# Attention value products issued every second round, with a four-slot transposed-probability buffer and a smaller scratch for squares

A Trainium2 kernel in raw Bass, reviewed for correctness before it was run.

## The reference

~~~python
import jax, jax.numpy as jnp
from jax import lax
import numpy as np
D_MODEL = 1024
BATCH = 1
SEQ = 256
DEPTH = 2
CHUNK = 64
Q_BLOCK = 128
RMS_EPS = 1e-6
ROPE_THETA = 10000.0
NEG_INF = -1e30
A_HEADS = 16
A_KV_HEADS = 2
A_GROUP = A_HEADS // A_KV_HEADS
A_HEAD_DIM = 64
A_WINDOW = 128
A_WIN_CHUNKS = A_WINDOW // CHUNK
B_HEADS = 8
B_Q_LORA = 384
B_KV_LORA = 256
B_NOPE = 64
B_ROPE = 32
B_V = 64
B_QK = B_NOPE + B_ROPE
D_FF = 4 * D_MODEL
IN_SPLITS = (A_HEADS * A_HEAD_DIM, A_KV_HEADS * A_HEAD_DIM, A_KV_HEADS * A_HEAD_DIM,
             B_Q_LORA, B_KV_LORA + B_ROPE, D_MODEL, D_MODEL)
IN_COLS = sum(IN_SPLITS)
IN_OFFSETS = tuple(int(v) for v in np.cumsum(IN_SPLITS)[:-1])
kernel_name = "hybrid_swa_sink_mla_gated_encoder"
def rms_norm(x, g):
    xf = x.astype(jnp.float32)
    y = xf * lax.rsqrt(jnp.mean(xf * xf, axis=-1, keepdims=True) + RMS_EPS)
    return (y * g.astype(jnp.float32)).astype(x.dtype)
def rope_angles(positions, dim):
    inv_freq = ROPE_THETA ** (-jnp.arange(0, dim, 2, dtype=jnp.float32) / dim)
    ang = positions.astype(jnp.float32)[..., None] * inv_freq
    return jnp.cos(ang), jnp.sin(ang)
def apply_rope(x, cos, sin):
    c = cos[:, :, None, :]
    s = sin[:, :, None, :]
    xf = x.astype(jnp.float32)
    x1, x2 = jnp.split(xf, 2, axis=-1)
    return jnp.concatenate([x1 * c - x2 * s, x2 * c + x1 * s], axis=-1).astype(x.dtype)
def swa_sink_attention(q, k, v, sinks):
    B, S = q.shape[:2]
    n_chunks = S // CHUNK
    qc = q.reshape(B, n_chunks, CHUNK, A_KV_HEADS, A_GROUP, A_HEAD_DIM)
    def band(t):
        tc = t.reshape(B, n_chunks, CHUNK, A_KV_HEADS, A_HEAD_DIM)
        tp = jnp.pad(tc, ((0, 0), (A_WIN_CHUNKS - 1, 0), (0, 0), (0, 0), (0, 0)))
        return jnp.concatenate([tp[:, j:j + n_chunks] for j in range(A_WIN_CHUNKS)], axis=2)
    kb = band(k)
    vb = band(v)
    key_chunk = (jnp.arange(n_chunks)[:, None] - (A_WIN_CHUNKS - 1)
                 + jnp.repeat(jnp.arange(A_WIN_CHUNKS), CHUNK)[None, :])
    valid = key_chunk >= 0
    scale = A_HEAD_DIM ** -0.5
    s = jnp.einsum('bcqkgd,bcskd->bckgqs', qc, kb).astype(jnp.float32) * scale
    s = jnp.where(valid[None, :, None, None, None, :], s, NEG_INF)
    sink = sinks.astype(jnp.float32).reshape(A_KV_HEADS, A_GROUP)[None, None, :, :, None, None]
    logits = jnp.concatenate([s, jnp.broadcast_to(sink, s.shape[:-1] + (1,))], axis=-1)
    p = jax.nn.softmax(logits, axis=-1)[..., :-1].astype(v.dtype)
    o = jnp.einsum('bckgqs,bcskd->bcqkgd', p, vb)
    return o.reshape(B, S, A_HEADS * A_HEAD_DIM)
def mla_attention(q, k, v):
    B, S = q.shape[:2]
    n_blocks = S // Q_BLOCK
    qb = q.reshape(B, n_blocks, Q_BLOCK, B_HEADS, B_QK).transpose(1, 0, 2, 3, 4)
    key_chunk = jnp.arange(S) // CHUNK
    scale = B_QK ** -0.5
    def block(args):
        qi, i = args
        s = jnp.einsum('bqhd,bkhd->bhqk', qi, k).astype(jnp.float32) * scale
        q_chunk = (i * Q_BLOCK + jnp.arange(Q_BLOCK)) // CHUNK
        mask = key_chunk[None, :] <= q_chunk[:, None]
        s = jnp.where(mask[None, None], s, NEG_INF)
        p = jax.nn.softmax(s, axis=-1).astype(v.dtype)
        return jnp.einsum('bhqk,bkhd->bqhd', p, v)
    o = lax.map(block, (qb, jnp.arange(n_blocks)))
    return o.transpose(1, 0, 2, 3, 4).reshape(B, S, B_HEADS * B_V)
def hybrid_layer(x, cos_a, sin_a, cos_b, sin_b, g_mix_pre, g_mix_post, g_mlp_pre, g_mlp_post,
                 w_in, b_gate, sinks, q_norm, kv_norm, w_uq, w_ukv, w_oa, w_ob, w_out,
                 w_mlp_in, w_mlp_out):
    B, S = x.shape[:2]
    u = rms_norm(x, g_mix_pre)
    proj = u @ w_in
    qa, ka, va, cq, ckv, ga, gb = jnp.split(proj, IN_OFFSETS, axis=-1)
    qa = apply_rope(qa.reshape(B, S, A_HEADS, A_HEAD_DIM), cos_a, sin_a)
    ka = apply_rope(ka.reshape(B, S, A_KV_HEADS, A_HEAD_DIM), cos_a, sin_a)
    va = va.reshape(B, S, A_KV_HEADS, A_HEAD_DIM)
    y_a = swa_sink_attention(qa, ka, va, sinks)
    cq = rms_norm(cq, q_norm)
    qb = (cq @ w_uq).reshape(B, S, B_HEADS, B_QK)
    q_nope, q_pe = jnp.split(qb, [B_NOPE], axis=-1)
    qb = jnp.concatenate([q_nope, apply_rope(q_pe, cos_b, sin_b)], axis=-1)
    c_kv, k_pe = jnp.split(ckv, [B_KV_LORA], axis=-1)
    c_kv = rms_norm(c_kv, kv_norm)
    kv = (c_kv @ w_ukv).reshape(B, S, B_HEADS, B_NOPE + B_V)
    k_nope, vb = jnp.split(kv, [B_NOPE], axis=-1)
    k_pe = apply_rope(k_pe[:, :, None, :], cos_b, sin_b)
    kb = jnp.concatenate([k_nope, jnp.broadcast_to(k_pe, (B, S, B_HEADS, B_ROPE))], axis=-1)
    y_b = mla_attention(qb, kb, vb)
    gate_a = jax.nn.sigmoid(ga + b_gate[0])
    gate_b = jax.nn.sigmoid(gb + b_gate[1])
    mixed = gate_a * (y_a @ w_oa) + gate_b * (y_b @ w_ob)
    x = x + rms_norm(mixed @ w_out, g_mix_post)
    h = rms_norm(x, g_mlp_pre)
    h = jnp.square(jax.nn.relu(h @ w_mlp_in)) @ w_mlp_out
    return x + rms_norm(h, g_mlp_post)
def setup_inputs(seed: int = 0) -> dict:
    key = jax.random.key(seed)
    ks = jax.random.split(key, 24)
    def w(k, shape, fan_in):
        return jax.random.normal(k, shape, jnp.float32) * fan_in ** -0.5
    def gain(k, n):
        return 1.0 + 0.05 * jax.random.normal(k, (DEPTH, n), jnp.float32)
    x = jax.random.normal(ks[0], (BATCH, SEQ, D_MODEL), jnp.float32)
    positions = jnp.broadcast_to(jnp.arange(SEQ, dtype=jnp.int32)[None, :], (BATCH, SEQ))
    return {
        "x": x,
        "positions": positions,
        "g_mix_pre": gain(ks[1], D_MODEL),
        "g_mix_post": gain(ks[2], D_MODEL),
        "g_mlp_pre": gain(ks[3], D_MODEL),
        "g_mlp_post": gain(ks[4], D_MODEL),
        "w_in": w(ks[5], (DEPTH, D_MODEL, IN_COLS), D_MODEL),
        "b_gate": 0.1 * jax.random.normal(ks[6], (DEPTH, 2, D_MODEL), jnp.float32),
        "sinks": 0.5 * jax.random.normal(ks[7], (DEPTH, A_HEADS), jnp.float32),
        "q_norm": gain(ks[8], B_Q_LORA),
        "kv_norm": gain(ks[9], B_KV_LORA),
        "w_uq": w(ks[10], (DEPTH, B_Q_LORA, B_HEADS * B_QK), B_Q_LORA),
        "w_ukv": w(ks[11], (DEPTH, B_KV_LORA, B_HEADS * (B_NOPE + B_V)), B_KV_LORA),
        "w_oa": w(ks[12], (DEPTH, A_HEADS * A_HEAD_DIM, D_MODEL), A_HEADS * A_HEAD_DIM),
        "w_ob": w(ks[13], (DEPTH, B_HEADS * B_V, D_MODEL), B_HEADS * B_V),
        "w_out": w(ks[14], (DEPTH, D_MODEL, D_MODEL), D_MODEL),
        "w_mlp_in": w(ks[15], (DEPTH, D_MODEL, D_FF), D_MODEL),
        "w_mlp_out": w(ks[16], (DEPTH, D_FF, D_MODEL), D_FF),
    }
def reference(x, positions, g_mix_pre, g_mix_post, g_mlp_pre, g_mlp_post, w_in, b_gate, sinks,
              q_norm, kv_norm, w_uq, w_ukv, w_oa, w_ob, w_out, w_mlp_in, w_mlp_out):
    cos_a, sin_a = rope_angles(positions, A_HEAD_DIM)
    cos_b, sin_b = rope_angles(positions, B_ROPE)
    for l in range(DEPTH):
        x = hybrid_layer(x, cos_a, sin_a, cos_b, sin_b,
                         g_mix_pre[l], g_mix_post[l], g_mlp_pre[l], g_mlp_post[l],
                         w_in[l], b_gate[l], sinks[l], q_norm[l], kv_norm[l],
                         w_uq[l], w_ukv[l], w_oa[l], w_ob[l], w_out[l],
                         w_mlp_in[l], w_mlp_out[l])
    return x
_drawn_inputs = setup_inputs
def setup_inputs(seed=0):
    import zlib
    import numpy as np
    out = dict(_drawn_inputs(seed))
    spreads = {}
    factors = {'sinks': 8.0}
    for name, (base, spread) in spreads.items():
        noise = np.random.default_rng([zlib.crc32(name.encode()), seed]).standard_normal(out[name].shape)
        drawn = base * np.exp(spread * noise) if base else spread * noise
        out[name] = __import__('jax').numpy.asarray(drawn.astype(out[name].dtype))
    for name, factor in factors.items():
        out[name] = (out[name] * factor).astype(out[name].dtype)
    return out
~~~

## The kernel before

This version passed the check below.

Parts that the change does not touch are left out, as marked.

~~~python
from contextlib import ExitStack
import concourse.bass as bass
import numpy as np
from concourse import mybir
F32 = mybir.dt.float32
F32R = mybir.dt.float32r
I32 = mybir.dt.int32
BF16 = mybir.dt.bfloat16
ALU = mybir.AluOpType
ACT = mybir.ActivationFunctionType
AX = mybir.AxisListType.X
P = 128
D = 1024
SEQ = 256
DEPTH = 2
CHUNK = 64
TT = SEQ // P
KD = D // P
EPS = 1e-6
THETA = 10000.0
NEG = -1e30
AH, AKV, AD = 16, 2, 64
AG = AH // AKV
BH, BQL, BKL, BN, BR, BV = 8, 384, 256, 64, 32, 64
BQK = BN + BR
DFF = 4 * D
COL = 512
KQ, KV = BQL // P, BKL // P
C_Q, C_KV, C_CQ = 0, AH * AD, AH * AD + 2 * AKV * AD
C_CKV = C_CQ + BQL
C_GATE = C_CKV + BKL + BR
SCALE_A = AD ** -0.5
SCALE_B = BQK ** -0.5
NCHUNK = SEQ // CHUNK
BK = BQK + NCHUNK
NPAIR = AG // 2
NGAIN = KD + KD + KQ + KV
G_PRE, G_MLP, G_QN, G_KVN = 0, KD, 2 * KD, 2 * KD + KQ
GAINS = ((G_PRE, KD), (G_MLP, KD), (G_QN, KQ), (G_KVN, KV))
LOADS = (
# ... lines 41 to 44 left out
NL = len(LOADS)
NP = 2 * NL
RAW = 4
RING = 4
MJ = DFF // COL
L_MLP = 32
L_LOOP = L_MLP + 6
LOOP_J = MJ - 3
# ... lines 53 to 55 left out
    return upto, sum(KQ if LOADS[m][0] in ("uqp", "uqn") else 1 for m in range(n % RAW, NL, RAW))
def piece_rows(p):
    nk = LOADS[p // 2][1]
    cut = (nk + 1) // 2
    return (0, cut) if p % 2 == 0 else (cut, nk)
QUANTA = ([("A", 1, 0, 0, NPAIR), ("A", 0, 0, 0, 8), ("A", 1, 1, NPAIR, NPAIR)]
          + [("A", c, g, NPAIR * g, NPAIR) for g in range(AKV) for c in (2, 3)]
          + [("B", 0, 0, h, 4) for h in (0, 4)] + [("B", 1, 0, h, 2) for h in (0, 2, 4, 6)])
NQ = len(QUANTA)
NA = sum(q[0] == "A" for q in QUANTA)
CONST_STEPS = 10
NROUND = 10
P_STEP = 28
YLAST = [1, 2, 4, 6, 8, 12]
NY = len(YLAST)
def quanta_of(r):
    return [i for i in (2 * r - 1, 2 * r) if 0 <= i < NQ]
def fill_order():
    out = [("x", t, h) for t in range(TT) for h in range(2)]
    out += [("cq", 0), ("cq", 1), ("angles",), ("ckv",), ("kA",), ("kpe",), ("qpe",)]
    for r in range(NROUND):
        out += [("P", i) for i in quanta_of(r - 1)]
    out += [("mix", c, t) for c in range(2) for t in range(TT)]
    out += [("xm", t, h) for t in range(TT) for h in range(2)]
    out += [("h", t) for t in range(TT)]
    return out
FILLS = fill_order()
NF = len(FILLS)
FILL = {name: i for i, name in enumerate(FILLS)}
HI_KINDS = ("x", "cq", "ckv", "mix", "xm", "h")
HI_FILL = {name: i for i, name in enumerate(f for f in FILLS if f[0] in HI_KINDS)}
NHI = len(HI_FILL)
assert NF % 2 == 0
PROJ = {n: i for i, n in enumerate(("kv", "uqp", "uqn", "ukv0", "ukv1"))}
POOL_ROPED = {n: i for i, n in enumerate(("kA", "kpe", "qB"))}
GATED = {n: i for i, n in enumerate(("g0", "g1", "g2", "g3", "oa0", "ob0", "oa1", "ob1"))}
SUMS = {n: i for i, n in enumerate((s, t) for s in ("x", "cq", "ckv", "mixpost", "xm", "mlppost") for t in range(TT))}
NSUM = len(SUMS)
SUM_PARTS = [(n, h) for n in SUMS for h in range(2 if n[0] in ("mixpost", "mlppost") else 1)]
NPART = len(SUM_PARTS)
WIDTH = {"x": D, "cq": BQL, "ckv": BKL, "mixpost": D, "xm": D, "mlppost": D}
# ... lines 97 to 109 left out
def build(nc, x_d, pos_d, g_mix_pre, g_mix_post, g_mlp_pre, g_mlp_post, w_in, b_gate, sinks_d, q_norm,
          kv_norm, w_uq, w_ukv, w_oa, w_ob, w_out, w_mlp_in, w_mlp_out, out_d):
    ctx = ExitStack()
    with ctx:
        def sb(name, shape, dt=F32):
            return ctx.enter_context(nc.sbuf_tensor(name, shape, dt))
        def sem(name):
            return ctx.enter_context(nc.semaphore(name))
        raw = sb("raw", [P, RAW, 4 * COL])
        w_hi = sb("w_hi", [P, RING, 2 * COL], F32R)
        w_lo = sb("w_lo", [P, RING, 2 * COL], F32R)
        s1_both = sb("s1_both", [P, 2, KD, SEQ], F32R)
        s1_hi, s1_lo = s1_both[:, 0], s1_both[:, 1]
        s2_hi = sb("s2_hi", [P, KD, SEQ], F32R)
        s2_lo = sb("s2_lo", [P, KD, SEQ], F32R)
        yb_hi = sb("yb_hi", [P, 4, SEQ], F32R)
        yb_lo = sb("yb_lo", [P, 4, SEQ], F32R)
        x = sb("x", [P, TT, D])
        tok = sb("tok", [P, TT, D])
        gate_a = sb("gate_a", [P, TT, D])
        gate_b = sb("gate_b", [P, TT, D])
        relu_h = sb("relu_h", [P, TT, COL])
        latent = sb("latent", [P, TT, BQL + BKL + BR])
        k_a = tok[:, 1, COL:D].rearrange("p (t g c) -> p t g c", t=TT, g=AKV)
        turned_cs = tok[:, 0, COL:D].rearrange("p (a n) -> p a n", a=2)
        v_ends = sb("v_ends", [P, NCHUNK - 1, AKV, AD])
        v_first = sb("v_first", [P, AKV, 2 * AD])
        v_b = sb("v_b", [P, TT, BH * BV])
        qT_a = sb("qT_a", [P, AKV, NCHUNK, 2, NPAIR // 2, 2 * CHUNK])
        kT_a = sb("kT_a", [P, 2, AKV, SEQ])
        qT_b = sb("qT_b", [BK, BH, SEQ])
        kT_b = sb("kT_b", [BK, BH, SEQ])
        probs = sb("probs", [P, 2, COL])
        probsT = sb("probsT", [P, 2, COL])
        neg_m = sb("neg_m", [P, TT * (AH + BH)])
        row_max = sb("row_max", [P, TT * (AH + BH)])
        row_sum = sb("row_sum", [P, TT * (AH + BH)])
        sink_e = sb("sink_e", [P, TT * AH])
        denom = sb("denom", [P, TT * (AH + BH)])
        neg_sink = sb("neg_sink", [P, AKV * NPAIR])
        sink_in = sb("sink_in", [P, AH])
        bias_g = sb("bias_g", [P, 2 * D])
        post_g = sb("post_g", [P, 2, D])
        squares = sb("squares", [P, 2, D], BF16)
        sums = sb("sums", [P, 2, NSUM])
        var = sb("var", [P, NSUM])
        rstd = sb("rstd", [P, NSUM])
        norm_k = sb("norm_k", [P, 3, 1])
        rstd2 = sb("rstd2", [P, TT])
        rstd2_mean = sb("rstd2_mean", [P, TT])
        gain_rows, gain_rest = post_g[0:DEPTH * KD, 0, 0:P], post_g[0:DEPTH * (NGAIN - KD), 1, 0:P]
        gain_all = sb("gain_all", [P, DEPTH + 1, NGAIN])
        gain = sb("gain", [P, NGAIN])
        ident = sb("ident", [P, P])
        pos_i = sb("pos_i", [P, TT], I32)
        pos_f = sb("pos_f", [P, TT])
        freq = sb("freq", [P, AD // 2])
        ang = sb("ang", [P, TT, AD // 2])
        turns = sb("turns", [P, TT, AD // 2])
        cost = sb("cost", [P, TT, AD // 2])
        sint = sb("sint", [P, TT, 2, AD // 2])
        acc = [ctx.enter_context(nc.psum_tensor(f"acc{i}", [P, COL], F32)) for i in range(4)]
        sc = [ctx.enter_context(nc.psum_tensor(f"sc{i}", [P, COL], F32)) for i in range(2)]
        tp = [ctx.enter_context(nc.psum_tensor(f"tp{i}", [P, COL], F32)) for i in range(2)]
# ... lines 174 to 200 left out
        y_hi = sem("y_hi")
        pv_done = sem("pv_done")
        y_out = sem("y_out")
        gated_out = sem("gated_out")
        tanh_done = sem("tanh_done")
# ... lines 206 to 250 left out
        def stationary(name):
# ... lines 252 to 257 left out
            if kind == "y":
                yi = name[1]
                if yi < 4:
                    return s2_hi, s2_lo, 4 * (yi % 2), 4, yi // 2
                return yb_hi, yb_lo, 0, 4, yi - 4
            if kind == "mix":
                return s1_hi, s1_lo, 4 * name[1], 4, name[2]
            if kind == "h":
                return s2_hi, s2_lo, 0, 4, name[1]
        def bank(name):
            return tp[FILL[name] % 2]
        def bank_done(name):
            return tp_done[FILL[name] % 2]
        def bank_turn(pos, name):
# ... lines 272 to 282 left out
        def first_of_y(i):
            return next(y for y in range(NY) if i <= YLAST[y])
        def rope(eng, steps, scratch, q, heads, half, t, stride):
            n = 2 * heads * half
# ... lines 287 to 380 left out
        def _(pool):
# ... lines 382 to 429 left out
            def sink_terms(pos, i):
                kind, t, gr, h, n = QUANTA[i]
                c = q_col(i)
                pool.wait_ge(neg_max, pos.count(NQ, i + 1))
                g.tensor_tensor(sink_e[:, c:c + n], neg_m[:, c:c + n], neg_sink[:, h:h + n],
                                ALU.subtract).then_inc(sink_arg, 1)
                pool.wait_ge(probs_ready, pos.count(NQ, i + 1))
                pool.wait_ge(sink_exp, pos.count(NA, i + 1))
                g.tensor_tensor(denom[:, c:c + n], row_sum[:, c:c + n], sink_e[:, c:c + n], ALU.add)\
                    .then_inc(denom_ready, 1)
            def scale_probs(pos, i):
                n, w = quantum_shape(i)
                c = q_col(i)
                pool.wait_ge(denom_inverse, pos.count(NQ, i + 1))
                view = probs[:, i % 2, :].rearrange("p (a w) -> p a w", a=n)
                g.tensor_tensor(view, view, denom[:, c:c + n].unsqueeze(2).to_broadcast([P, n, w]),
                                ALU.mult).then_inc(probs_scaled, 1)
            origin = steps.n
            for l in range(DEPTH):
# ... lines 449 to 490 left out
                for t in range(TT):
# ... lines 492 to 494 left out
                    pool.wait_ge(pool_roped, pos.count(6, 2 * POOL_ROPED["qB"] + t + 1))
                pool.wait_ge(bank_done(("kpe",)), bank_turn(pos, ("kpe",)))
                g.tensor_copy(kT_b[BN:BQK, 1:BH, :], kT_b[BN:BQK, 0:1, :].to_broadcast([BR, BH - 1, SEQ]))\
                    .then_inc(k_pe_spread, 1)
                pool.wait_ge(k_pe_spread, pos.count(1, 1))
                for i in range(NQ):
                    if i < NA:
                        sink_terms(pos, i)
# ... lines 503 to 520 left out
        def _(act):
# ... lines 522 to 546 left out
            def turned_hi(pos, name):
                act.wait_ge(tp_full, pos.count(NF, FILL[name] + 1))
                b, kind = bank(name), name[0]
                if kind == "ckv":
                    for t in range(TT):
# ... lines 552 to 567 left out
            def turned_copy(pos, name):
                act.wait_ge(tp_full, pos.count(NF, FILL[name] + 1))
                b = bank(name)
                if name[0] == "angles":
                    ins = s.copy(turned_cs, b[:, :].rearrange("p (a n) -> p a n", a=2))
# ... lines 573 to 577 left out
                elif name[0] == "kpe":
                    ins = s.copy(kT_b[BN:BQK, 0, :], b[0:BR, 0:SEQ])
                else:
                    for i in range(4):
                        ins = s.copy(qT_b[BN:BQK, i::4, :], b[i * BR:(i + 1) * BR, :].rearrange("p (h n) -> p h n", h=2))
                ins.then_inc(bank_done(name), 1)
            def nope_copy(dst, h0, src):
                for odd in range(2):
                    ins = s.copy(dst[0:BN, h0 + odd:h0 + 4:2, :],
                                 src[odd * BN:(odd + 1) * BN, :].rearrange("p (h n) -> p h n", h=2))
                ins.then_inc(proj_out, 1)
            def y_high(pos, yi):
                act.wait_ge(pv_done, pos.count(NQ, YLAST[yi] + 1))
                h, _, k0, nk, t = stationary(("y", yi))
                s.copy(h[:, k0:k0 + nk, t * P:(t + 1) * P], acc[2 + yi % 2][:, :].rearrange("p (k n) -> p k n", k=nk))\
                    .then_inc(y_hi, 1)
            def sum_squares(name, part, src):
                c = SUMS[name]
                scale = rstd2_mean[:, name[1]:name[1] + 1] if name[0] == "mlppost" else WIDTH[name[0]] ** -0.5
                return s.activation(squares[:, name[1], part * COL:part * COL + src.free_size()], src, ACT.Square,
                                    scale=scale, accum_out=sums[:, part, c:c + 1])
            def sum_x(pos, name, at):
                act.wait_ge(x_loaded[name[1]], 16)
                act.wait_ge(x_ready[name[1]], pos.count(4, at))
                sum_squares(name, 0, x[:, name[1], :]).then_inc(sums_ready, 1)
            def rs(name):
                c = SUMS[name]
                return rstd[:, c:c + 1]
            def wait_rstd(pos, name):
                act.wait_ge(rstd_ready, pos.count(NSUM, SUMS[name] + 1))
            def used(pos, p, per_j=8):
                act.wait_ge(piece_used, pos.count(NP, RING + p + 1, per_j))
            def post_sums(pos, name, p, between=None):
                t = name[1]
                for c in range(2):
                    if t == 0:
                        act.wait_ge(tile0_done, pos.count(4, (0 if name[0] == "mixpost" else 2) + c + 1))
# ... lines 615 to 635 left out
            def exps(pos, i):
                kind, t, g, h, n = QUANTA[i]
                n, w = quantum_shape(i)
                c = q_col(i)
                act.wait_ge(neg_max, pos.count(NQ, i + 1))
                if i >= 2:
                    act.wait_ge(tp_full, pos.count(NF, FILL[("P", i - 2)] + 1))
# ... lines 643 to 648 left out
            for l in range(DEPTH):
# ... lines 650 to 705 left out
                for c, p in ((0, 25), (1, 27)):
                    hi(pos, p + 3 - c)
                    used(pos, p)
                    nope_copy(kT_b, 4 * c, acc[2 * c])
                    for t in range(TT):
                        ins = s.copy(v_b[:, t, 4 * c * BV:4 * (c + 1) * BV], acc[2 * c + 1][:, t * 4 * BV:(t + 1) * 4 * BV])
                    ins.then_inc(proj_out, 1)
                for r in range(NROUND):
                    for i in (2 * r - 1, 2 * r):
                        if 0 <= i < NQ:
                            exps(pos, i)
                        if 0 <= i < NA:
                            c, n = q_col(i), QUANTA[i][4]
                            act.wait_ge(sink_arg, pos.count(NA, i + 1))
                            s.activation(sink_e[:, c:c + n], sink_e[:, c:c + n], ACT.Exp).then_inc(sink_exp, 1)
                        if i % 2 == 1:
                            for yi in range(NY):
                                if YLAST[yi] in quanta_of(r - 2):
                                    y_high(pos, yi)
                            hi(pos, P_STEP + 3 + 2 * r)
                    if r % 2 == 0 and 0 < r <= 8:
                        c = r // 2 - 1
                        gt = gate_a if c < 2 else gate_b
                        for t in range(TT):
                            act.wait_ge(gated_out, pos.count(16, 2 * c + t + 1))
                            v = gt[:, t, (c % 2) * COL:(c % 2 + 1) * COL]
                            s.activation(v, v, ACT.Tanh, scale=0.5).then_inc(tanh_done, 1)
                    hi(pos, P_STEP + 4 + 2 * r)
                p = P_STEP + 2 * NROUND
                hi(pos, p + 4)
                hi(pos, 55 + 1)
                turned_hi(pos, ("mix", 0, 0))
                turned_hi(pos, ("mix", 0, 1))
                hi(pos, 57 + 3)
                turned_hi(pos, ("mix", 1, 0))
# ... lines 741 to 794 left out
        def _(dve):
# ... lines 796 to 841 left out
            def turned_lo(pos, name):
                dve.wait_ge(tp_hi, pos.count(NHI, HI_FILL[name] + 1))
                b, kind = bank(name), name[0]
                if kind == "ckv":
                    for t in range(TT):
                        for k in range(KV):
                            i = 2 * t + k
                            ins = v.scalar_tensor_tensor(
                                out=s2_lo[:, KQ + k, t * P:(t + 1) * P], in0=b[:, i * P:(i + 1) * P],
                                scalar=gain[:, G_KVN + k:G_KVN + k + 1],
                                in1=s2_hi[:, KQ + k, t * P:(t + 1) * P].bitcast(F32), op0=ALU.mult, op1=ALU.subtract)
                    ins.then_inc(bank_done(name), 1)
                    return
                h, low, k0, nk, t = stationary(name)
# ... lines 856 to 859 left out
                if kind == "mix":
                    v.scalar_tensor_tensor(out=dst, in0=src, scalar=0.5, in1=hiv, op0=ALU.mult,
                                           op1=ALU.subtract).then_inc(bank_done(name), 1)
                elif col is None:
                    v.tensor_tensor(dst, src, hiv, ALU.subtract).then_inc(bank_done(name), 1)
                else:
                    for k in range(nk):
                        ins = v.scalar_tensor_tensor(out=dst[:, k, :], in0=src[:, k, :],
                                                     scalar=gain[:, col + k:col + k + 1], in1=hiv[:, k, :],
                                                     op0=ALU.mult, op1=ALU.subtract)
                    ins.then_inc(bank_done(name), 1)
            def h_lo_of(pos, j, k0):
                for b in range(2):
                    dve.wait_ge(h_hi, pos.count(TT * (MJ - 1), TT * (j - 1) + b + 1, TT))
                    kk = slice(k0 + 2 * b, k0 + 2 * b + 2)
                    v.tensor_tensor(s2_lo[:, kk, :], bank_of_h(tok, b), s2_hi[:, kk, :].bitcast(F32), ALU.subtract)\
                        .then_inc(h_split, 1)
            def sum_h(pos, j, p):
                dve.wait_ge(piece_used, pos.count(NP, RING + p + 1, 8))
                for b in range(2):
                    dve.wait_ge(h_ready, pos.count(TT * MJ, TT * (j - 1) + b + 1, TT))
                    for f in range(2):
                        bank = h_banks[2 * b + f]
                        ins = v.tensor_reduce(relu_h[:, b, f * SEQ:(f + 1) * SEQ],
                                              bank[:, :].rearrange("p (a n) -> p n a", a=2), AX, ALU.add)
                    ins.then_inc(h_summed, 1)
            def turned_copy(pos, name):
                dve.wait_ge(tp_full, pos.count(NF, FILL[name] + 1))
                i = name[1]
                if i >= 2:
                    dve.wait_ge(pv_done, pos.count(NQ, i - 1))
                v.tensor_copy(probsT[:, i % 2, :], bank(name)[:, :]).then_inc(bank_done(name), 1)
            def multiply_q(pos, c, u):
                src = (acc[2:4], sc)[c][u][:, :].rearrange("p (x c q) -> p x c q", x=2, c=NCHUNK)
                for odd in range(2):
                    rows = slice(odd * AD, (odd + 1) * AD)
                    for a in range(2):
                        to = slice((a + odd) % 2 * AD, ((a + odd) % 2 + 1) * AD)
                        table = turned_cs[rows, a].rearrange("p (c q) -> p c q", c=NCHUNK).unsqueeze(1)\
                            .to_broadcast([AD, 2, NCHUNK, CHUNK])
                        ins = v.tensor_tensor(qT_a[to, c, :, odd, u].rearrange("p c (x q) -> p x c q", x=2), src[rows], table,
                                              ALU.mult)
                ins.then_inc(q_multiplied, 1)
            def turned(pos, name):
                turned_lo(pos, name) if name in HI_FILL else turned_copy(pos, name)
            def invert(pos, i):
                n = QUANTA[i][4]
                c = q_col(i)
                if i < NA:
                    dve.wait_ge(denom_ready, pos.count(NA, i + 1))
                else:
                    dve.wait_ge(probs_ready, pos.count(NQ, i + 1))
                v.reciprocal(denom[:, c:c + n], (denom if i < NA else row_sum)[:, c:c + n]).then_inc(denom_inverse, 1)
            def y_low(pos, yi):
                dve.wait_ge(y_hi, pos.count(NY, yi + 1))
                h, low, k0, nk, t = stationary(("y", yi))
                v.tensor_tensor(low[:, k0:k0 + nk, t * P:(t + 1) * P], acc[2 + yi % 2][:, :].rearrange("p (k n) -> p k n", k=nk),
                                h[:, k0:k0 + nk, t * P:(t + 1) * P].bitcast(F32), ALU.subtract).then_inc(y_out, 1)
            def used(pos, p):
                dve.wait_ge(piece_used, pos.count(NP, RING + p + 1))
# ... lines 920 to 924 left out
            def row_maxima(pos, i):
                kind, t, g, h, n = QUANTA[i]
                n, w = quantum_shape(i)
                c = q_col(i)
                dve.wait_ge(scores_ready, pos.count(NQ, i + 1))
                steps.link(v.tensor_reduce(row_max[:, c:c + n],
                                           sc[i % 2][:, :].rearrange("p (h k) -> p h k", h=n), AX, ALU.max))
# ... lines 932 to 982 left out
            for l in range(DEPTH):
# ... lines 984 to 1016 left out
                lo(pos, 20)
                dve.wait_ge(bank_done(("angles",)), bank_turn(pos, ("angles",)))
                used(pos, 15)
                multiply_q(pos, 0, 0)
                lo(pos, 22)
                multiply_q(pos, 0, 1)
                lo(pos, 26)
                used(pos, 23)
                multiply_q(pos, 1, 0)
                lo(pos, 28)
                multiply_q(pos, 1, 1)
                lo(pos, 30)
                for r in range(NROUND):
                    for i in quanta_of(r):
                        row_maxima(pos, i)
                    for i in quanta_of(r - 1):
                        turned(pos, ("P", i))
                    for i in (2 * r - 1, 2 * r):
                        if 0 <= i < NQ:
                            invert(pos, i)
                        if i % 2 == 1:
                            for yi in range(NY):
                                if YLAST[yi] in quanta_of(r - 2):
                                    y_low(pos, yi)
                            lo(pos, P_STEP + 3 + 2 * r)
                    if r % 2 == 1 and r < 8:
                        gate_logits(pos, r // 2)
                    lo(pos, P_STEP + 4 + 2 * r)
                p = P_STEP + 2 * NROUND
                dve.wait_ge(tanh_done, pos.count(4 * TT, 4 * TT))
                gated(pos, p - 1, gate_a, 0, sc)
                lo(pos, p + 4)
                lo(pos, 53 + 1)
                gated(pos, 51, gate_b, 0, acc[0:2])
                lo(pos, 55)
                mix(pos, 0)
                lo(pos, 55 + 1)
                turned(pos, ("mix", 0, 0))
                turned(pos, ("mix", 0, 1))
                gated(pos, 53, gate_a, 1, acc[2:4])
# ... lines 1057 to 1071 left out
                for h in range(2):
                    dve.wait_ge(bank_done(("xm", 1, h)), bank_turn(pos, ("xm", 1, h)))
                v.tensor_copy(gain[:, :], gain_all[:, l + 1, :]).then_inc(gains_now, 1)
                lo(pos, 72)
# ... lines 1076 to 1109 left out
        def _(pe):
# ... lines 1111 to 1123 left out
            def turn(pos, name, blocks):
                b = bank(name)
                pe.wait_ge(bank_done(name), pos.count(NF // 2, FILL[name] // 2 + 1))
                for i, src in reversed(list(enumerate(blocks))):
                    rows = src.free_size()
                    ins = nc.tensor.transpose(b[0:rows, i * P:(i + 1) * P], src, ident[:, :])
                ins.then_inc(tp_full, 1)
            def turned(pos, name):
                pe.wait_ge(bank_done(name), bank_turn(pos, name))
            def product(pos, p, k0, stat, banks, start=False, stop=False, tiles=(0, 1), release=True, mark=None,
                        free=None, between=None):
                a, b = piece_rows(p)
                N = LOADS[p // 2][2]
# ... lines 1137 to 1162 left out
            def first_product(pos, p0, kind, turned0=False):
                N = LOADS[p0 // 2][2]
                def part(t, xs, ws, pieces, first=False, last=False, release=False):
                    for i in pieces:
                        w = split_view(ws, p0 + i).rearrange("p (k n) -> p k n", k=2)
# ... lines 1168 to 1178 left out
                if not turned0:
                    idle_product(4)
                    turn_x(pos, kind, 0, (0,))
                    idle_product(6)
                part(0, s1_hi, w_hi, [0], first=True)
                if not turned0:
                    turn_x(pos, kind, 0, (1,))
                part(0, s1_hi, w_hi, [1])
                part(0, s1_hi, w_lo, range(2))
                turned(pos, (kind, 0, 0))
                part(0, s1_lo, w_hi, range(2))
                part(0, s1_hi, w_hi, range(2, 4))
                turned(pos, (kind, 0, 1))
                part(0, s1_lo, w_hi, range(2, 4))
                turn_x(pos, kind, 1)
                part(0, s1_hi, w_lo, range(2, 4), last=True)
                part(1, s1_hi, w_hi, range(4), first=True)
                for i in range(4):
                    part(1, s1_hi, w_lo, [i])
                    if i % 2 == 0:
                        turned(pos, (kind, 1, i // 2))
                    part(1, s1_lo, w_hi, [i], last=True, release=True)
            def turned_product(pos, p, banks, free=None, between=None):
                for i in range(4):
# ... lines 1203 to 1206 left out
                    for f in range(4):
                        if i == 0 and f % 2 == 0 and free is not None:
                            free(f // 2)
                        out, cols = banks[f // 2][:, (f % 2) * SEQ:(f % 2 + 1) * SEQ], slice(f * P, (f + 1) * P)
                        for k in range(2):
                            kk = 2 * i + k
# ... lines 1213 to 1216 left out
            def turned_piece(pos, p, stat, k0, banks, block, first, last, free=None, release=True):
# ... lines 1218 to 1221 left out
                for f in range(2 * len(banks)):
                    if first and f % 2 == 0 and free is not None:
                        free(f // 2)
                    out = banks[f // 2][:, (f % 2) * SEQ:(f % 2 + 1) * SEQ]
                    for k in range(b - a):
                        kk = k0 + a + k
# ... lines 1228 to 1230 left out
                if release:
                    ins.then_inc(piece_used, 1)
            def token_piece(pos, p, stat, k0, bank, cols, first, last):
                h, low = stat
                a, b = piece_rows(p)
                pe.wait_ge(lo_ready, pos.count(NP, 2 * RAW + p + 1))
                wh, wl = (split_view(w, p).rearrange("p (k n) -> p k n", k=b - a) for w in (w_hi, w_lo))
                for t in range(TT):
                    tk = slice(t * P, (t + 1) * P)
                    for k in range(b - a):
                        kk = k0 + a + k
                        out = bank[:, t * SEQ:(t + 1) * SEQ]
                        mm(out, h[:, kk, tk], cols(wh, k), start=(first and k == 0 and t == 0), stop=False)
                        mm(out, h[:, kk, tk], cols(wl, k), start=False, stop=False)
# ... lines 1245 to 1250 left out
            def scores(pos, i):
                kind, t, g, h, n = QUANTA[i]
                n, w = quantum_shape(i)
                if i >= 2:
                    pe.wait_ge(probs_ready, pos.count(NQ, i - 1))
                b = sc[i % 2]
                for a in range(n):
# ... lines 1258 to 1266 left out
            def turn_probs(pos, i):
                n, w = quantum_shape(i)
                pe.wait_ge(probs_scaled, pos.count(NQ, i + 1))
                if i < NA:
                    blocks = [probs[:, i % 2, b * P:(b + 1) * P] for b in range(COL // P)]
                else:
                    blocks = [probs[:, i % 2, a * w + b * P:a * w + (b + 1) * P] for b in range(w // P) for a in range(n)]
                turn(pos, ("P", i), blocks)
            def values_a(pos, i):
                kind, c, g, h, n = QUANTA[i]
                turned(pos, ("P", i))
                yi = first_of_y(i)
                if yi >= 2 and i - 1 in YLAST:
                    pe.wait_ge(y_out, pos.count(NY, yi - 1))
                cols = slice(c % 2 * CHUNK, (c % 2 + 1) * CHUNK)
                outs = [acc[2 + gg][:, :].rearrange("p (a x n) -> p a x n", a=2, x=2)[:, :, :, cols] for gg in range(AKV)]
                if c == 0:
                    for gg in range(AKV):
                        pt = probsT[:, i % 2, gg * SEQ:(gg + 1) * SEQ].rearrange("p (a x q) -> p a x q", a=2, x=2)
                        ins = mm(outs[gg], v_first[:, gg, :], pt, start=True, stop=True)
                else:
                    pt = probsT[:, i % 2, :].rearrange("p (a e x q) -> p e a x q", a=2, e=2, x=2)
                    for odd in range(2):
                        rows = slice(odd * AD, (odd + 1) * AD)
                        ins = mm(outs[g][rows], v_ends[:, c - 1, g, :], pt[:, odd], start=True, stop=True)
                ins.then_inc(pv_done, 1)
            def values(pos, i):
                kind, t, g, h, n = QUANTA[i]
                n, w = quantum_shape(i)
                yi = first_of_y(i)
                turned(pos, ("P", i))
                if i - 1 in YLAST:
                    if yi >= 2:
                        pe.wait_ge(y_out, pos.count(NY, yi - 1))
                y = acc[2 + yi % 2]
                for pair in range(n // 2):
                    cols = slice((h // 2 + pair) * P, (h // 2 + pair + 1) * P)
                    for b in range(w // P):
                        for odd in range(2):
                            a = 2 * pair + odd
                            pt = probsT[:, i % 2, (b * n + a) * P:(b * n + a + 1) * P]
                            vv = v_b[:, b, (h + a) * BV:(h + a + 1) * BV]
                            ins = mm(y[odd * BV:(odd + 1) * BV, cols], vv, pt, start=(b == 0), stop=(b == w // P - 1))
                ins.then_inc(pv_done, 1)
            def projected(pos, name):
                return lambda t: pe.wait_ge(proj_out, pos.count(10, 2 * PROJ[name] + t + 1))
            def gate_free(pos, name):
                return lambda t: pe.wait_ge(gated_out, pos.count(16, 2 * GATED[name] + t + 1))
            pair = [acc[0:2], acc[2:4]]
            for l in range(DEPTH):
                pos = Pos(l)
                first_product(pos, 0, "x", turned0=l > 0)
                for i, p in enumerate(range(4, 8)):
                    product(pos, p, 4 * (i // 2), s1, pair[1], i == 0, i == 3)
                    if l == 0 and i == 0:
                        turn_rest()
                def latent_free(n):
                    return lambda t: pe.wait_ge(latent_out, pos.count(2 * TT, n * TT + t + 1))
# ... lines 1325 to 1358 left out
                for r in range(NROUND):
                    for i in (2 * r - 1, 2 * r):
                        if i < 2:
                            pe.wait_ge(q_multiplied, pos.count(4, 3 if r == 0 else 4))
                        if i == NA:
                            turned(pos, ("qpe",))
                            pe.wait_ge(k_pe_spread, pos.count(1, 1))
                        if 0 <= i < NQ:
                            scores(pos, i)
                        if i - 2 in quanta_of(r - 1):
                            turn_probs(pos, i - 2)
                    for i in (2 * r, 2 * r + 1):
                        p, free = P_STEP + i, None
                        if i % 4 == 0 and i < 16:
                            free = projected(pos, "ukv0") if i == 0 else gate_free(pos, f"g{i // 4 - 1}")
                        if i < 16:
                            product(pos, p, 4 * (i % 4 // 2), s1, pair[0], i % 4 == 0, i % 4 == 3, free=free)
                        else:
                            product(pos, p, 4 * (i % 4 // 2), s2, sc, i % 4 == 0, i % 4 == 3)
                    if r == 1:
                        pe.wait_ge(proj_out, pos.count(10, 2 * PROJ["ukv1"] + 2))
                    for i in quanta_of(r - 1):
                        (values_a if i < NA else values)(pos, i)
                product(pos, 48, 0, s2, pair[1], True, False)
                product(pos, 49, 0, s2, pair[1])
                pe.wait_ge(y_out, pos.count(NY, NY))
                product(pos, 50, 0, yb, pair[0], True, False, free=gate_free(pos, "g3"))
                product(pos, 51, 0, yb, pair[0], False, True)
                product(pos, 52, 4, s2, pair[1])
                product(pos, 53, 4, s2, pair[1], False, True)
                for t in range(TT):
                    pe.wait_ge(mixed, pos.count(4, t + 1))
                    turn(pos, ("mix", 0, t), [tok[:, t, k * P:(k + 1) * P] for k in range(4)])
                product(pos, 54, 0, yb, sc, True, False, free=gate_free(pos, "oa0"))
                product(pos, 55, 0, yb, sc, False, True)
                turned(pos, ("mix", 0, 1))
                product(pos, 56, 0, s1, pair[0], True)
                product(pos, 57, 0, s1, pair[0])
                for t in range(TT):
                    pe.wait_ge(mixed, pos.count(4, 2 + t + 1))
                    turn(pos, ("mix", 1, t), [tok[:, t, COL + k * P:COL + (k + 1) * P] for k in range(4)])
                product(pos, 58, 0, s1, pair[1], True)
                product(pos, 59, 0, s1, pair[1])
# ... lines 1402 to 1411 left out
                def mlp_in_wide(pos, p):
                    for i in range(4):
                        pe.wait_ge(lo_ready, pos.count(NP, 2 * RAW + p + i + 1, 8))
                        wh, wl = (split_view(w, p + i).rearrange("p (k n) -> p k n", k=2) for w in (w_hi, w_lo))
                        for f in range(4):
                            bank, cols = h_banks[f], slice(f * P, (f + 1) * P)
                            for k in range(2):
                                kk = 2 * i + k
                                mm(bank[:, :].rearrange("p (a n) -> p a n", a=2), wh[:, k, cols], s1_both[:, :, kk, :],
                                   start=(i == 0 and k == 0), stop=False)
                                ins = mm(bank[:, SEQ:2 * SEQ], wl[:, k, cols], s1_hi[:, kk, :], start=False,
                                         stop=(i == 3 and k == 1))
                        ins.then_inc(piece_used, 1)
# ... lines 1425 to 1450 left out
_INS = ["x", "positions", "g_mix_pre", "g_mix_post", "g_mlp_pre", "g_mlp_post", "w_in", "b_gate", "sinks",
        "q_norm", "kv_norm", "w_uq", "w_ukv", "w_oa", "w_ob", "w_out", "w_mlp_in", "w_mlp_out"]
def kernel(**inputs):
# ... lines 1454 to 1458 left out
    for name in _INS:
        a = np.ascontiguousarray(inputs[name])
        arrays["in_" + name] = a
        args.append(nc.dram_tensor("in_" + name, a.shape, mybir.dt.from_np(a.dtype), kind="ExternalInput").ap())
    out = nc.dram_tensor("out_x", (1, SEQ, D), F32, kind="ExternalOutput").ap()
# ... lines 1464 to 1467 left out
~~~

## The change

The change groups the probability-times-value products so that PE runs them in even rounds only, up to four quanta at a time, instead of after every round. `probsT` grows from two slots to four so that DVE can keep evacuating transposed probabilities while the products wait. The evacuation of finished attention blocks on ACT and DVE follows the new schedule through `valued_in(r - 1)`. The write-only `squares` scratch becomes one row of D shared by both token tiles, which returns part of the SBUF.

~~~diff
--- before.py
+++ after.py
@@ -69,8 +69,10 @@
 YLAST = [1, 2, 4, 6, 8, 12]
 NY = len(YLAST)
 def quanta_of(r):
     return [i for i in (2 * r - 1, 2 * r) if 0 <= i < NQ]
+def valued_in(r):
+    return quanta_of(r - 2) + quanta_of(r - 1) if r % 2 == 0 else []
 def fill_order():
     out = [("x", t, h) for t in range(TT) for h in range(2)]
     out += [("cq", 0), ("cq", 1), ("angles",), ("ckv",), ("kA",), ("kpe",), ("qpe",)]
     for r in range(NROUND):
@@ -139,9 +141,9 @@
         kT_a = sb("kT_a", [P, 2, AKV, SEQ])
         qT_b = sb("qT_b", [BK, BH, SEQ])
         kT_b = sb("kT_b", [BK, BH, SEQ])
         probs = sb("probs", [P, 2, COL])
-        probsT = sb("probsT", [P, 2, COL])
+        probsT = sb("probsT", [P, 4, COL])
         neg_m = sb("neg_m", [P, TT * (AH + BH)])
         row_max = sb("row_max", [P, TT * (AH + BH)])
         row_sum = sb("row_sum", [P, TT * (AH + BH)])
         sink_e = sb("sink_e", [P, TT * AH])
@@ -149,9 +151,9 @@
         neg_sink = sb("neg_sink", [P, AKV * NPAIR])
         sink_in = sb("sink_in", [P, AH])
         bias_g = sb("bias_g", [P, 2 * D])
         post_g = sb("post_g", [P, 2, D])
-        squares = sb("squares", [P, 2, D], BF16)
+        squares = sb("squares", [P, D], BF16)
         sums = sb("sums", [P, 2, NSUM])
         var = sb("var", [P, NSUM])
         rstd = sb("rstd", [P, NSUM])
         norm_k = sb("norm_k", [P, 3, 1])
@@ -593,9 +595,9 @@
                     .then_inc(y_hi, 1)
             def sum_squares(name, part, src):
                 c = SUMS[name]
                 scale = rstd2_mean[:, name[1]:name[1] + 1] if name[0] == "mlppost" else WIDTH[name[0]] ** -0.5
-                return s.activation(squares[:, name[1], part * COL:part * COL + src.free_size()], src, ACT.Square,
+                return s.activation(squares[:, part * COL:part * COL + src.free_size()], src, ACT.Square,
                                     scale=scale, accum_out=sums[:, part, c:c + 1])
             def sum_x(pos, name, at):
                 act.wait_ge(x_loaded[name[1]], 16)
                 act.wait_ge(x_ready[name[1]], pos.count(4, at))
@@ -719,9 +721,9 @@
                             act.wait_ge(sink_arg, pos.count(NA, i + 1))
                             s.activation(sink_e[:, c:c + n], sink_e[:, c:c + n], ACT.Exp).then_inc(sink_exp, 1)
                         if i % 2 == 1:
                             for yi in range(NY):
-                                if YLAST[yi] in quanta_of(r - 2):
+                                if YLAST[yi] in valued_in(r - 1):
                                     y_high(pos, yi)
                             hi(pos, P_STEP + 3 + 2 * r)
                     if r % 2 == 0 and 0 < r <= 8:
                         c = r // 2 - 1
@@ -885,11 +887,11 @@
                     ins.then_inc(h_summed, 1)
             def turned_copy(pos, name):
                 dve.wait_ge(tp_full, pos.count(NF, FILL[name] + 1))
                 i = name[1]
-                if i >= 2:
-                    dve.wait_ge(pv_done, pos.count(NQ, i - 1))
-                v.tensor_copy(probsT[:, i % 2, :], bank(name)[:, :]).then_inc(bank_done(name), 1)
+                if i >= 4:
+                    dve.wait_ge(pv_done, pos.count(NQ, i - 3))
+                v.tensor_copy(probsT[:, i % 4, :], bank(name)[:, :]).then_inc(bank_done(name), 1)
             def multiply_q(pos, c, u):
                 src = (acc[2:4], sc)[c][u][:, :].rearrange("p (x c q) -> p x c q", x=2, c=NCHUNK)
                 for odd in range(2):
                     rows = slice(odd * AD, (odd + 1) * AD)
@@ -1035,9 +1037,9 @@
                         if 0 <= i < NQ:
                             invert(pos, i)
                         if i % 2 == 1:
                             for yi in range(NY):
-                                if YLAST[yi] in quanta_of(r - 2):
+                                if YLAST[yi] in valued_in(r - 1):
                                     y_low(pos, yi)
                             lo(pos, P_STEP + 3 + 2 * r)
                     if r % 2 == 1 and r < 8:
                         gate_logits(pos, r // 2)
@@ -1281,12 +1283,12 @@
                 cols = slice(c % 2 * CHUNK, (c % 2 + 1) * CHUNK)
                 outs = [acc[2 + gg][:, :].rearrange("p (a x n) -> p a x n", a=2, x=2)[:, :, :, cols] for gg in range(AKV)]
                 if c == 0:
                     for gg in range(AKV):
-                        pt = probsT[:, i % 2, gg * SEQ:(gg + 1) * SEQ].rearrange("p (a x q) -> p a x q", a=2, x=2)
+                        pt = probsT[:, i % 4, gg * SEQ:(gg + 1) * SEQ].rearrange("p (a x q) -> p a x q", a=2, x=2)
                         ins = mm(outs[gg], v_first[:, gg, :], pt, start=True, stop=True)
                 else:
-                    pt = probsT[:, i % 2, :].rearrange("p (a e x q) -> p e a x q", a=2, e=2, x=2)
+                    pt = probsT[:, i % 4, :].rearrange("p (a e x q) -> p e a x q", a=2, e=2, x=2)
                     for odd in range(2):
                         rows = slice(odd * AD, (odd + 1) * AD)
                         ins = mm(outs[g][rows], v_ends[:, c - 1, g, :], pt[:, odd], start=True, stop=True)
                 ins.then_inc(pv_done, 1)
@@ -1303,9 +1305,9 @@
                     cols = slice((h // 2 + pair) * P, (h // 2 + pair + 1) * P)
                     for b in range(w // P):
                         for odd in range(2):
                             a = 2 * pair + odd
-                            pt = probsT[:, i % 2, (b * n + a) * P:(b * n + a + 1) * P]
+                            pt = probsT[:, i % 4, (b * n + a) * P:(b * n + a + 1) * P]
                             vv = v_b[:, b, (h + a) * BV:(h + a + 1) * BV]
                             ins = mm(y[odd * BV:(odd + 1) * BV, cols], vv, pt, start=(b == 0), stop=(b == w // P - 1))
                 ins.then_inc(pv_done, 1)
             def projected(pos, name):
@@ -1374,15 +1376,15 @@
                         if i < 16:
                             product(pos, p, 4 * (i % 4 // 2), s1, pair[0], i % 4 == 0, i % 4 == 3, free=free)
                         else:
                             product(pos, p, 4 * (i % 4 // 2), s2, sc, i % 4 == 0, i % 4 == 3)
-                    if r == 1:
+                    if r == 2:
                         pe.wait_ge(proj_out, pos.count(10, 2 * PROJ["ukv1"] + 2))
-                    for i in quanta_of(r - 1):
+                    for i in valued_in(r):
                         (values_a if i < NA else values)(pos, i)
+                pe.wait_ge(y_out, pos.count(NY, NY))
                 product(pos, 48, 0, s2, pair[1], True, False)
                 product(pos, 49, 0, s2, pair[1])
-                pe.wait_ge(y_out, pos.count(NY, NY))
                 product(pos, 50, 0, yb, pair[0], True, False, free=gate_free(pos, "g3"))
                 product(pos, 51, 0, yb, pair[0], False, True)
                 product(pos, 52, 4, s2, pair[1])
                 product(pos, 53, 4, s2, pair[1], False, True)
~~~

## The check

The check is the build for the chip, then a run in the instruction-level simulator with its race detector on. The run must end, and the outputs must be finite and agree with the reference within bounds. The ways it can end:

A. it passes
B. a data race: two accesses to the same memory (SBUF, PSUM or DRAM) that nothing orders, a PSUM bank conflict among them
C. a semaphore race: a wait that different increments can meet, or an increment or clear that is not ordered with a wait and can change what the wait sees
D. deadlock or hang: instructions wait on each other for ever, whether the build finds the cycle, the simulator stops, or the run times out
E. NaN or inf turns up in an output or on the way
F. wrong values: finite, but they differ from the reference by more than the check allows
G. a read of memory that was never written or still holds another tile's data, or an access out of bounds
H. the build refuses the kernel: no space, an operand or instruction that the hardware rules do not allow, or a check of the builder such as low-precision accumulation
I. the chip stops the program with an error

## The review, before the run

**Schedule.** `quanta_of` gives round 0: [0], 1: [1,2], 2: [3,4], 3: [5,6], 4: [7,8], 5: [9,10], 6: [11,12]. So `valued_in` gives r=2: 0–2, r=4: 3–6, r=6: 7–10, r=8: 11–12, and nothing elsewhere. All 13 quanta appear once, in order, and `pv_done` still rises by 13 per layer. `y_high` and `y_low` use `valued_in(r - 1)`: blocks 0,1 at r=3, blocks 2,3 at r=5, block 4 at r=7, block 5 at r=9. `NROUND = 10` includes that last round, and the `i % 2 == 1` branch runs even when i is past `NQ`. Six increments, as before.

**probsT.** DVE writes slot `i % 4`; PE reads the same slot after `turned(pos, ("P", i))`. Reuse waits for `pos.count(NQ, i - 3)`, which is the completion of quantum i-4. The largest batch, 3–6, uses slots 3,0,1,2. All three PE reads were changed to `% 4`. Reuse across the layer boundary is ordered through `pv_done`, `y_hi` and `y_out`.

**Deadlock.**
- DVE in round r copies `quanta_of(r - 1)` and needs products from `quanta_of(r - 3)`, issued in PE round r-1 or r-2.
- For example, copies 11,12 in round 7 need products 7,8 from PE round 6. Those need copies 7 and 8, done by DVE round 5.
- The transpose banks turn over without any wait on the current batch.
- PE issues a round's weight pieces before its values, so `lo(pos, P_STEP + 3 + 2 * r)` needs piece 27+2r, used in PE round r-1 ahead of that round's values. No cycle appears.

**acc[2:4].**
- Quantum 3 waits `y_out` ≥ 1, 5 waits ≥ 2, 7 waits ≥ 3, 9 waits ≥ 4. These come from DVE rounds 3, 3, 5 and 5, before PE rounds 4 and 6.
- While ACT drains block 0 from `acc[2]`, quantum 2 writes only `acc[3]`. The later pairs split the same way, so no bank is read and written together.
- The ukv1 evacuation guard moves to r == 2, ahead of the first value product. Until then PE writes only `acc[0:2]`, the score banks and `tp`. The B scores that use `kT_b` start in round 4.

**Tail.** Block 5 now leaves `acc[3]` in DVE round 9, after `lo` of piece 48, so `lo_ready` no longer protects `product(pos, 48, 0, s2, pair[1], True, False)`. The moved `pe.wait_ge(y_out, pos.count(NY, NY))` covers it. In DVE round 9, `y_low` of block 5 needs only PE round 8, so that wait is reachable. Pieces 44–47 read `s2` after PE has already waited `y_out` ≥ 4 at quantum 9.

**Space.** `probsT` adds 4096 bytes per partition and `squares` gives back 2048. The listed tensors come to about 226.5 KB after the change, against 229,376 active bytes (Trainium skill, "SBUF — State Buffer"). It fits if little is reserved and the omitted lines allocate nothing large.

**squares: least trust.** Both tiles now write `squares[:, part * COL:...]`. `sum_x` for tile 0 and tile 1 can run back to back on ACT, and their waits on `x_loaded` and `x_ready` do not prove that the first write finished. It is a write after a write on one in-order engine, and nothing reads the data; the result goes to distinct `sums` columns.

The Trainium skill ("VectorE: DVE Perf Modes") warns of same-engine reads after writes, which this is not. Still, the kernel guards some same-engine reuse, as DVE does with `bank_done(("xm", 1, h))` before overwriting `gain`. A strict detector could object here.

**Numerics.** The same matmuls run with the same start flags and operands. Only their time changes. No slot is read before it is written.

Chances: A 0.58, B 0.26, C 0.02, D 0.04, E 0.01, F 0.02, G 0.01, H 0.05, I 0.01.

Forecast: A

## The result

The version failed with a data race.

~~~text
RaceCondition: Single-core race (core 0)
WRITE(squares) without proper synchronization with prior op WRITE(squares) which is Activation instruction #23, but this WRITE is only synchronized with Activation instructions through #14.
Prior Instruction I-930 : ACT Activation wait:S[x_ready0]>=2 out=[dt.bfloat16@squares_set:[[1024, 128], [1, 1024]], dt.float32@sums_set:[[24, 128], [1, 1]]] in=[dt.float32@x_set:[[2048, 128], [1, 1024]], 0, 0.03125, 0] func=ActivationFunctionType.Square  update:S[sums_ready]++1
Current Instruction I-933 : ACT Activation wait:S[x_ready1]>=2 out=[dt.bfloat16@squares_set:[[1024, 128], [1, 1024]], dt.float32@sums_set+1:[[24, 128], [1, 1]]] in=[dt.float32@x_set+1024:[[2048, 128], [1, 1024]], 0, 0.03125, 0] func=ActivationFunctionType.Square  update:S[sums_ready]++1
~~~

## The repair

A later version passed the same check. Against the failing version:

~~~diff
--- before.py
+++ after.py
@@ -146,34 +146,33 @@
         neg_m = sb("neg_m", [P, TT * (AH + BH)])
         row_max = sb("row_max", [P, TT * (AH + BH)])
         row_sum = sb("row_sum", [P, TT * (AH + BH)])
         sink_e = sb("sink_e", [P, TT * AH])
         denom = sb("denom", [P, TT * (AH + BH)])
         neg_sink = sb("neg_sink", [P, AKV * NPAIR])
         sink_in = sb("sink_in", [P, AH])
         bias_g = sb("bias_g", [P, 2 * D])
         post_g = sb("post_g", [P, 2, D])
-        squares = sb("squares", [P, D], BF16)
+        squares = sb("squares", [P, 2, D], BF16)
         sums = sb("sums", [P, 2, NSUM])
         var = sb("var", [P, NSUM])
         rstd = sb("rstd", [P, NSUM])
         norm_k = sb("norm_k", [P, 3, 1])
         rstd2 = sb("rstd2", [P, TT])
         rstd2_mean = sb("rstd2_mean", [P, TT])
         gain_rows, gain_rest = post_g[0:DEPTH * KD, 0, 0:P], post_g[0:DEPTH * (NGAIN - KD), 1, 0:P]
         gain_all = sb("gain_all", [P, DEPTH + 1, NGAIN])
         gain = sb("gain", [P, NGAIN])
         ident = sb("ident", [P, P])
         pos_i = sb("pos_i", [P, TT], I32)
         pos_f = sb("pos_f", [P, TT])
         freq = sb("freq", [P, AD // 2])
-        ang = sb("ang", [P, TT, AD // 2])
-        turns = sb("turns", [P, TT, AD // 2])
+        ang, turns = (probsT[:, 3, a * AD:(a + 1) * AD].rearrange("p (t i) -> p t i", t=TT) for a in range(2))
         cost = sb("cost", [P, TT, AD // 2])
         sint = sb("sint", [P, TT, 2, AD // 2])
         acc = [ctx.enter_context(nc.psum_tensor(f"acc{i}", [P, COL], F32)) for i in range(4)]
         sc = [ctx.enter_context(nc.psum_tensor(f"sc{i}", [P, COL], F32)) for i in range(2)]
         tp = [ctx.enter_context(nc.psum_tensor(f"tp{i}", [P, COL], F32)) for i in range(2)]
         raw_full = [sem(f"raw_full{i}") for i in range(RAW)]
         hi_ready = sem("hi_ready")
         lo_ready = sem("lo_ready")
         piece_used = sem("piece_used")
@@ -590,19 +589,19 @@
                 ins.then_inc(proj_out, 1)
             def y_high(pos, yi):
                 act.wait_ge(pv_done, pos.count(NQ, YLAST[yi] + 1))
                 h, _, k0, nk, t = stationary(("y", yi))
                 s.copy(h[:, k0:k0 + nk, t * P:(t + 1) * P], acc[2 + yi % 2][:, :].rearrange("p (k n) -> p k n", k=nk))\
                     .then_inc(y_hi, 1)
             def sum_squares(name, part, src):
                 c = SUMS[name]
                 scale = rstd2_mean[:, name[1]:name[1] + 1] if name[0] == "mlppost" else WIDTH[name[0]] ** -0.5
-                return s.activation(squares[:, part * COL:part * COL + src.free_size()], src, ACT.Square,
+                return s.activation(squares[:, name[1], part * COL:part * COL + src.free_size()], src, ACT.Square,
                                     scale=scale, accum_out=sums[:, part, c:c + 1])
             def sum_x(pos, name, at):
                 act.wait_ge(x_loaded[name[1]], 16)
                 act.wait_ge(x_ready[name[1]], pos.count(4, at))
                 sum_squares(name, 0, x[:, name[1], :]).then_inc(sums_ready, 1)
             def rs(name):
                 c = SUMS[name]
                 return rstd[:, c:c + 1]
             def wait_rstd(pos, name):
~~~

## Which parts matter

Each of these was run through the same check:

- only the part of the repair at lines 155 to 155 (from `squares = sb("squares", [P, D], BF16)`) of the failing version: was refused by the build ("AssertionError: ran out of SBUF while allocating tensor sint (dt.float32[128, 2, 2, 32]); need 512B, have 32B (base=229312, top=229344) /   line 1466, in kernel: build(nc, *args, out) /   line 172, in build: sint = sb("sint", [P, TT, 2, AD // 2])")
- only the part of the repair at lines 169 to 170 (from `ang = sb("ang", [P, TT, AD // 2])`) of the failing version: failed with a data race, as before
- only the part of the repair at lines 599 to 599 (from `return s.activation(squares[:, part * COL:part * COL + src.free_size()`) of the failing version: was refused by the build ("IndexError: too many indices for AP: access pattern is 2-dimensional, but 3 were indexed /   line 522, in build: @block.scalar /   line 662, in _: sum_x(pos, ("x", t), 2)")
- the repair without its part at lines 155 to 155 (from `squares = sb("squares", [P, D], BF16)`) of the failing version: was refused by the build ("IndexError: too many indices for AP: access pattern is 2-dimensional, but 3 were indexed /   line 521, in build: @block.scalar /   line 661, in _: sum_x(pos, ("x", t), 2)")
- the repair without its part at lines 169 to 170 (from `ang = sb("ang", [P, TT, AD // 2])`) of the failing version: was refused by the build ("AssertionError: ran out of SBUF while allocating tensor sint (dt.float32[128, 2, 2, 32]); need 512B, have 32B (base=229312, top=229344) /   line 1466, in kernel: build(nc, *args, out) /   line 172, in build: sint = sb("sint", [P, TT, 2, AD // 2])")
- the repair without its part at lines 599 to 599 (from `return s.activation(squares[:, part * COL:part * COL + src.free_size()`) of the failing version: was refused by the build ("IndexError: slice (Some(0), Some(1024), None) for dimension 1 is out of range [0, 2] for [128, 2, 1024] /   line 521, in build: @block.scalar /   line 661, in _: sum_x(pos, ("x", t), 2)")

## Why

**The fault.** Two lines of the change make both token tiles use the same bytes of scratch. `squares = sb("squares", [P, D], BF16)` drops the tile dimension. `return s.activation(squares[:, part * COL:part * COL + src.free_size()], src, ACT.Square,` drops `name[1]`, which used to choose the row.

**The order of events.**
- `sum_x` for x tile 0 is I-930. It waits `x_ready0` ≥ 2 and writes `squares` with pattern `[[1024, 128], [1, 1024]]` at offset 0.
- `sum_x` for x tile 1 is I-933. It waits `x_ready1` ≥ 2 and writes the same pattern at the same offset.
- The scale 0.03125 is 1024 ** -0.5, and the sums go to columns 0 and 1, which are `SUMS[("x", 0)]` and `SUMS[("x", 1)]`. Only `squares` overlaps.
- Neither wait in `sum_x`, on `x_loaded` or on `x_ready`, counts the completion of the first Square. That instruction increments `sums_ready`, and nothing on ACT waits for it in between.

The tool states this in its own terms. The prior write is Activation instruction #23, and the current write is synchronized only through #14. Being on one engine and in program order does not count as ordering for this detector between two Activation instructions. In the version before, tile 0 wrote row 0 and tile 1 wrote row 1, so the question did not arise for this pair.

**The repair.** Two parts remove the fault: `squares = sb("squares", [P, 2, D], BF16)` and the restored `name[1]` in `sum_squares`. They belong together, because the repair without either one is refused with an IndexError. They cure the overlap itself: the two writes go to disjoint bytes, and no wait is needed between them.

The third part, which makes `ang` and `turns` views of `probsT[:, 3, ...]`, has no bearing on the race. Alone, it failed with a data race as before. It is needed only for space. The wider `squares` costs 2048 more bytes per partition, and without the views the build stops at `sint`: "need 512B, have 32B (base=229312, top=229344)". That is 480 bytes short. `ang` and `turns` take 2 × 32 × 4 = 256 bytes each, so the views free 512 bytes and 32 remain. Slot 3 gets its first transposed probabilities with quantum 3, and the full repair passed, so that sharing is ordered to the detector's satisfaction.

The new value schedule, the four slots of `probsT`, the `valued_in` conditions and the moved `y_out` wait all stay in the passing version, so they are not at fault. Their only link is space: `probsT` grew by 4096 bytes, and the smaller `squares` gave back 2048.

**Not settled.** The message shows one race. Whether other tile pairs that use the single row, such as `cq` or `mixpost`, would also be reported is not shown. Keeping one row and making ACT wait for the first Square's `sums_ready` increment before the second would be another way to order them; not run.

## On a chip

Probably only the checker objects. No printed line reads `squares`, and the accumulated results go to different columns of `sums`, so the order in which the two writes land changes no value; this rests on the code, with some lines left out. The Trainium skill ("VectorE: DVE Perf Modes") reports stale same-engine reads after writes, but nothing shown measures two overlapping ScalarE writes.

## The review in hindsight

The review found the exact spot. It named `squares` as the place of least trust and said that the waits on `x_loaded` and `x_ready` "do not prove that the first write finished". It gave B 0.26 and still chose A.

The step that went wrong is "It is a write after a write on one in-order engine, and nothing reads the data". That answers whether the result can be wrong. The check also asks whether anything orders two writes to the same bytes. The forecast leaned on the detector accepting program order on ACT, although the review allowed that a strict detector could object.

The code spoke against that assumption. `squares` was write-only already, yet it carried a tile dimension indexed by `name[1]`; keeping the two tiles' writes apart is the evident use of a second row that nobody reads. The `gain` guard, which the review itself quoted, has DVE wait on an increment made by DVE before it overwrites what it read. Pool likewise waits on its own `k_pe_spread`. A kernel that orders even these with semaphores is a sign that issue order on one engine should not be relied on.

The schedule, `probsT`, `acc` and tail analysis agrees with the repaired version, which keeps all of those lines and passes.

## What to carry to other kernels

When a change shrinks a scratch buffer, list every pair of writers that now share bytes, and find for each pair a semaphore wait or an explicit drain that proves the first has finished. This holds for a write-only buffer and for two instructions of one engine other than TensorE: the race detector here reported a write after a write between two Activation instructions. Before taking space from such a buffer, look for another with a disjoint lifetime, and find the wait or explicit drain that orders its last use before the new owner's first write; here the angle scratch could live in a `probsT` slot that is first needed later.
